# A change to a kernel

A Trainium2 kernel in raw Bass. Each change is traced through the code before it is run; then its result is given, and at the end why.

## The inputs

From the reference program:

~~~python
D_MODEL = 1024
BATCH = 1
SEQ = 256
DEPTH = 2
GRID_W = 64
HEAD_DIM = 64
N_HEADS_TOTAL = D_MODEL // HEAD_DIM
GROUP_HEADS = N_HEADS_TOTAL // 4
GROUP_KV_HEADS = GROUP_HEADS // 2
GQA_GROUP = GROUP_HEADS // GROUP_KV_HEADS
MIX_WIDTH = 4 * GROUP_HEADS * HEAD_DIM
ROPE_THETA = 10000.0
NORM_EPS = 1e-6
Q_BLOCK = 128
NEG_INF = -1e30
NA_WIN_ROWS = 8
NA_WIN_COLS = 16
MLA_Q_RANK = D_MODEL // 4
MLA_KV_RANK = D_MODEL // 8
MLA_NOPE = HEAD_DIM
MLA_ROPE = HEAD_DIM // 2
MLA_V = HEAD_DIM
SW_WINDOW = 128
D_FF = 2816
CONV_W = 3
SPLIT_SIZES = (
    GROUP_HEADS * HEAD_DIM, GROUP_HEADS * HEAD_DIM, GROUP_HEADS * HEAD_DIM,
    MLA_Q_RANK, MLA_KV_RANK, MLA_ROPE,
    GROUP_HEADS * HEAD_DIM, GROUP_KV_HEADS * HEAD_DIM, GROUP_KV_HEADS * HEAD_DIM,
    GROUP_HEADS * HEAD_DIM, GROUP_KV_HEADS * HEAD_DIM, GROUP_KV_HEADS * HEAD_DIM,
)
IN_COLS = sum(SPLIT_SIZES)
HEAD_DIM_2 = D_MODEL // 16
SB_HEADS = 6
ML_HEADS = 6
SG_GROUPS = 4
IN_WIDTH = sum(IN_SIZES)
def setup_inputs(seed=0):
    out = dict(first_inputs(seed))
    for name, value in second_inputs(seed + 1).items():
        if name != "x":
            out[name + "_2"] = value
    return out
def setup_inputs(seed=0):
    import zlib
    import numpy as np
    out = dict(_drawn_inputs(seed))
    spreads = {}
    factors = {'mla_q_gain': 2.866,
     'ax_q_gain': 3.139,
     'ax_k_gain': 3.065,
     'sw_sink': 8.0,
     'conv_b': 4.167,
     'norm1_g_2': 4.338,
     'sb_qn_g_2': 8.0,
     'sb_kn_g_2': 8.0,
     'ml_conv_b_2': 8.0,
     'ml_i_b_2': 64.0,
     'sg_vn_g_2': 8.0,
     'sg_b_2': 8.0,
     'out_g_2': 5.346,
     'norm2_g_2': 8.0}
    for name, (base, spread) in spreads.items():
        noise = np.random.default_rng([zlib.crc32(name.encode()), seed]).standard_normal(out[name].shape)
        drawn = base * np.exp(spread * noise) if base else spread * noise
        out[name] = jnp.asarray(drawn.astype(out[name].dtype))
    for name, factor in factors.items():
        out[name] = (out[name] * factor).astype(out[name].dtype)
    return out
~~~

## The kernel

This version passes the check below. Parts that the changes do not touch are left out, as marked.

~~~python
from collections import namedtuple
from contextlib import ExitStack
import numpy as np
import concourse.bass as bass
from concourse import mybir
F32 = mybir.dt.float32
F32R = mybir.dt.float32r
BF16 = mybir.dt.bfloat16
U32 = mybir.dt.uint32
ALU = mybir.AluOpType
ACT = mybir.ActivationFunctionType
AX = mybir.AxisListType.X
P = 128
T = 256
NT = T // P
D = 1024
KD = D // P
L = 2
HD = 64
# ... lines 20 to 28 left out
NF = FF // P
# ... lines 30 to 34 left out
PH = 8
TOPK = 16
NKEY = 128
def plan_of(sizes):
    plan, at = {}, 0
# ... lines 40 to 48 left out
def build(nc, a, out, dbg=None, blocks=(1, 2)):
    with ExitStack() as ctx:
# ... lines 51 to 57 left out
        ARENA_N = 45824
        HT_AT = ARENA_N
        arena_bytes = -(-nc.sbuf_base // 32) * 32
        ARENA = sb("ARENA", [P, ARENA_N + 2 * KD * T])
        part_tensors = {}
        bank = [ctx.enter_context(nc.psum_tensor(f"bank{i}", [P, 512], F32)) for i in range(8)]
        SLOTS = 12
        PIECES, PIECE_N = 8, 2 * 512
        w_loaded = [nc.alloc_semaphore(f"w_loaded{q}") for q in range(PIECES)]
        row_loaded = [nc.alloc_semaphore(f"row_loaded{s}") for s in range(SLOTS)]
        semaphores = {}
        numbers_used = set()
        def S(name):
            if name not in semaphores:
                semaphores[name] = nc.alloc_semaphore(name, row_loaded[-1].num + 1 + len(semaphores))
                numbers_used.add(semaphores[name].num)
            return semaphores[name]
# ... lines 75 to 87 left out
        ident = const("ident")
        def arena(at, n, parts=P):
            assert at + n <= ARENA_N + 2 * KD * T, (at, n)
            return ARENA[0:parts, at:at + n]
        def shaped(at, *shape):
            n = int(np.prod(shape))
            ap = arena(at, n)
            strides = [int(np.prod(shape[i + 1:])) for i in range(len(shape))]
            return view(ap, *zip(strides, shape))
# ... lines 97 to 104 left out
        def mm3(out_ap, w_hi, w_lo, x_hi, x_lo, start, stop):
            mm = nc.tensor.matmul
# ... lines 107 to 133 left out
        def post_norm(turn, done, out_bank, gain, gain_sem, mg, junk):
# ... lines 135 to 137 left out
            def act(act):
                act.wait_ge(*done)
                for t in range(NT):
                    for n in range(2):
                        if n == 1:
                            act.wait_ge(S(tag + "_scaled"), before + 2 * t + 1)
                        nc.scalar.activation(junk[:, 2 * t + n, :], out_bank[t][n][:, :], ACT.Square, scale=D ** -0.5,
                                             accum_out=ss[:, 2 * t + n:2 * t + n + 1]).then_inc(S(tag + "_squares"), 1)
# ... lines 146 to 153 left out
            def dve(dve):
                dve.wait_ge(*done)
# ... lines 156 to 164 left out
                for t in range(NT):
                    dve.wait_ge(S(tag + "_rstd"), before_x + t + 1)
                    nc.vector.scalar_tensor_tensor(X[:, t, :], mg[:, t, :], rstd[:, t:t + 1], X[:, t, :],
                                                   ALU.mult, ALU.add).then_inc(S(tag + "_x"), 1)
# ... lines 169 to 175 left out
        def pre_norm(tag, x_ready, l, which, xn, banks_read=None, first=4, turn=0, late=False):
# ... lines 177 to 180 left out
            def act_squares(act):
                for t in range(NT):
                    if x_ready:
                        act.wait_ge(*x_ready(t))
                    nc.scalar.activation(xn[:, t, :], X[:, t, :], ACT.Square, scale=D ** -0.5,
                                         accum_out=ss[:, t:t + 1]).then_inc(S(tag + "_squares"), 1)
# ... lines 187 to 202 left out
            def dve_low(dve, k0=0, k1=KD):
                for k in range(k0, k1):
                    dve.wait_ge(S(tag + "_hi"), before_k + k + 1)
                    nc.vector.scalar_tensor_tensor(HT_LO[:, k, :], bank[(k + first) % 8][:, 0:T], gain(k), HT_HI[:, k, :],
                                                   ALU.mult, ALU.subtract).then_inc(S(tag + "_lo"), 1)
# ... lines 208 to 228 left out
        def ring_linear(tag, w_view, raw_at, unit_at, chunks, ring):
            n_units = KD * len(chunks)
            def unit(n):
# ... lines 232 to 245 left out
            def high(act, n):
# ... lines 247 to 251 left out
                nc.scalar.copy(unit(n)[0], raw(n)).then_inc(S(tag + "_hi"), 1)
            def low(dve, n):
                dve.wait_ge(S(tag + "_hi"), n + 1)
                nc.vector.tensor_tensor(unit(n)[1], raw(n), unit(n)[0], ALU.subtract).then_inc(S(tag + "_lo"), 1)
# ... lines 256 to 272 left out
        def gated_ffn(tag, l, at, x_low):
# ... lines 274 to 298 left out
            def sp_down_early(sp):
                for s in range(2):
                    load_down(sp, s, s)
                sp.dma_start(arena(conv_at, NF * 8), a["conv_params"][l, :, :]).then_inc(s_("conv_loaded"), 16)
            def sp_rest(sp):
                with sp.Fori(1, NF // 2) as it:
                    for s in range(2):
                        j = it * 2 + s
                        sp.wait_ge(s_("up_lo"), it * 8 + 4 * (s - 1))
                        load_up(sp, j, s)
                        sp.wait_ge(s_("down_lo"), it * 4 + 2 * (s - 1))
                        load_down(sp, j, s)
            def pe_early(pe):
                pe.sem_inc(s_("up_used"), 2)
                pe.sem_inc(s_("down_used"), 2)
            def pe(pe):
                def up(s, j, first=False):
                    pe.wait_ge(s_("ubank_free"), j)
                    for u in range(4):
                        pe.wait_ge(s_("up_lo"), j * 4 + (u - 3))
                        side, half = u // 2, u % 2
# ... lines 320 to 352 left out
            def act_split_up(act, s, j, turn):
                act.wait_ge(s_(f"up_loaded{s}"), turn)
                act.wait_ge(s_("up_used"), j)
                for u in range(4):
                    nc.scalar.copy(up_hi[s][u], up_raw[s][:, u, :]).then_inc(s_("up_hi"), 1)
            def act_split_down(act, s, j, turn):
                act.wait_ge(s_(f"down_loaded{s}"), turn)
                act.wait_ge(s_("down_used"), j)
                for n in range(2):
                    nc.scalar.copy(down_hi[s][n], down_raw[s][:, n, :]).then_inc(s_("down_hi"), 1)
            def act_early(act):
                act.sem_inc(s_("ubank_free"), 2)
# ... lines 365 to 367 left out
            def act(act, fill):
# ... lines 369 to 378 left out
                def gelu(s, j):
                    act.wait_ge(s_("conv_ready"), j)
                    nc.scalar.activation(ge[s], cc[s][:, 0, :], ACT.Gelu_apprx_tanh).then_inc(s_("gelu_ready"), 1)
# ... lines 382 to 410 left out
            def dve_split_down(dve, s, j):
                for n in range(2):
                    dve.wait_ge(s_("down_hi"), j * 2 + (n - 1))
                    nc.vector.tensor_tensor(down_lo[s][n], down_raw[s][:, n, :], down_hi[s][n],
                                            ALU.subtract).then_inc(s_("down_lo"), 1)
# ... lines 416 to 456 left out
            return stage(sp_up_early=sp_up_early, sp_down_early=sp_down_early, sp_rest=sp_rest, pe_early=pe_early, pe=pe, act_early=act_early, act=act,
                         dve_early=dve_early, dve=dve, out_bank=[[bank[2 * t + n] for n in range(2)] for t in range(NT)],
                         done=(s_("down_used"), NF + 2))
# ... lines 460 to 471 left out
        def first_layers():
# ... lines 473 to 501 left out
            xn = shaped(post_gain_at + 2 * D, NT, D)
# ... lines 503 to 527 left out
            def mixing(l):
# ... lines 529 to 598 left out
                def act(act):
# ... lines 600 to 608 left out
                    def lat_squares():
                        act.drain()
                        for t in range(NT):
                            nc.scalar.activation(junk, z[:, t, B_CQ:B_CQ + 256], ACT.Square, accum_out=ssB[:, t:t + 1])
                            act.drain()
                            last = nc.scalar.activation(junk[:, 0:128], z[:, t, B_CKV:B_CKV + 128], ACT.Square,
                                                        accum_out=ssB[:, 2 + t:3 + t])
# ... lines 616 to 641 left out
                    def exps(h):
# ... lines 643 to 698 left out
                def dve(dve):
# ... lines 700 to 751 left out
                    def scaled(h):
# ... lines 753 to 755 left out
                        if masked[h]:
# ... lines 757 to 760 left out
                            add = bias[:, i, :, :] if kind == "na" else const("mask_sw", (T, NT), (1, T))
# ... lines 762 to 771 left out
                    def normalised(h):
# ... lines 773 to 777 left out
                        nc.vector.reciprocal(sums[:, h, :], sums[:, h, :]).then_inc(s_("att_recip"), 1)
# ... lines 779 to 781 left out
                    def low_part(pair):
                        dve.wait_ge(s_("att_hi"), pair + 1)
                        nc.vector.tensor_tensor(HT_LO[:, pair, :], bank[4 + pair % 2][:, 0:T], HT_HI[:, pair, :],
                                                ALU.subtract).then_inc(s_("att_lo"), 1)
# ... lines 786 to 825 left out
                def pe(pe):
# ... lines 827 to 859 left out
                    def scores(h):
# ... lines 861 to 875 left out
                    def turn(h):
# ... lines 877 to 1064 left out
            return ring
        def second_layers(ring):
# ... lines 1067 to 1073 stand in the diff
            heads_at = region(HEADS_AT, *[6 * T] * 4, NT * 384, NT * NH6 * 65, T, 4)
            sb_hi, sb_lo, ml_hi, ml_lo = [view(parts(at, 6 * T), (T, 6), (1, T)) for at in heads_at[0:4]]
            sbv = shaped(heads_at[4], NT, 384)
            vaug = shaped(heads_at[5], NT, NH6, 65)
            m_row, m_rows = ARENA[0:NH6, heads_at[6]:heads_at[6] + T], arena(heads_at[6], T)
            sgb = arena(heads_at[7], 4)
            z_at, qkc_at, qkm_at, sq_at, svg_at, conv_at, ifb_at = region(WQ_AT, NT * Z2, 6 * T, 6 * T, NT * 768, 256, 32, 2)
# ... lines 1081 to 1085 left out
            xn = shaped(XN_AT, NT, D)
# ... lines 1087 to 1116 left out
            def mixing_in(l, ring):
# ... lines 1118 to 1130 left out
                def unit(n):
# ... lines 1132 to 1139 left out
                def high(act, n):
# ... lines 1141 to 1145 left out
                    nc.scalar.copy(unit(n)[0], raw(n)).then_inc(S("in2_hi"), 1)
                def low(dve, n):
                    dve.wait_ge(S("in2_hi"), n + 1)
                    nc.vector.tensor_tensor(unit(n)[1], raw(n), unit(n)[0], ALU.subtract).then_inc(S("in2_lo"), 1)
# ... lines 1150 to 1188 left out
                def sb_high(act, g):
                    act.wait_ge(S("sb_turned"), 6)
                    nc.scalar.copy(sb_hi[:, g, :], bank[4 + g % 3][:, g // 3 * T:(g // 3 + 1) * T]).then_inc(S("sb_high"), 1)
                def sb_low(dve, g):
                    dve.wait_ge(S("sb_high"), 6)
                    nc.vector.tensor_tensor(sb_lo[:, g, :], bank[4 + g % 3][:, g // 3 * T:(g // 3 + 1) * T], sb_hi[:, g, :],
                                            ALU.subtract).then_inc(S("sb_low"), 1)
                def act(act, attend):
                    for n in range(UNITS, n_units):
# ... lines 1198 to 1223 left out
                        if (c, k) == (8, 7):
                            act.wait_ge(S("m_ready"), 1)
                            nc.scalar.activation(row(6), row(6), ACT.Exp, scale=-1.0).then_inc(S("em_ready"), 1)
# ... lines 1227 to 1233 left out
                        if (c, k) == (9, 7):
                            act.wait_ge(S("ml_silu"), 1)
                            nc.scalar.copy(ml_hi, qkm).then_inc(S("ml_high"), 1)
# ... lines 1237 to 1242 left out
                def dve(dve, attend):
# ... lines 1244 to 1256 left out
                    for n in range(UNITS, n_units):
# ... lines 1258 to 1306 left out
                        if (c, k) == (8, 5):
                            dve.drain()
                            tt(row(6), row(4), row(5), ALU.add).then_inc(S("m_ready"), 1)
# ... lines 1310 to 1338 left out
                    tt(ml_lo, qkm, ml_hi, ALU.subtract).then_inc(S("ml_low"), 1)
# ... lines 1340 to 1422 left out
            NPICK = PH * TOPK
            units = [(t, h) for t in range(NT) for h in range(PH)]
# ... lines 1425 to 1431 stand in the diff
            groups = [(0, (0, 2, 4)), (0, (1, 3, 5)), (1, (0, 2)), (1, (1, 3)), (1, (4, 5))]
            N_GROUPS = len(groups)
# ... lines 1434 to 1445 left out
            row_banks = [(bank[0], bank[1]), (bank[2], bank[3])]
# ... lines 1447 to 1450 left out
            HT = [shaped(HT_AT + t * 2 * D, KD, P) for t in range(NT)]
            wq_at = [WQ_AT + h % 4 * 2 * D for h in range(PH)]
            wq_at[4:6] = [UNIT_AT + s * 2 * D for s in (2, 3)]
            gain_row = arena(HT_AT + D, D)
            keysT = shaped(KEYS_AT, PH, 2, NKEY)
            gate_at, picked_at, dots_at, gelu_at, diag_at = region(GATES_AT, T, T, T, T, 4 * P)
            gate = shaped(gate_at, NT, NPICK)
            picked = shaped(picked_at, NT, NPICK).bitcast(U32)
            dots = shaped(dots_at, NT, NPICK)
# ... lines 1460 to 1465 stand in the diff
                pair = lambda at: shaped(at, 2, TOPK)
                return stage(rest=shaped(rest, 2, NKEY), sv=pair(sv), siu=pair(siu).bitcast(U32), si=pair(si),
                             best=arena(best, T), rest2=arena(rest2, T), bv=arena(bv, TOPK), bpu=arena(bpu, TOPK).bitcast(U32),
                             ku=pair(ku).bitcast(U32), kf=pair(kf), idx=pair(idx), number=arena(number, TOPK),
                             eq=shaped(eq_at, 2, TOPK, TOPK))
            choices = [choice(XN_AT + D, HT_AT + 7 * 512), choice(WORK_AT, WORK_AT + 1008)]
            Q_AT = WORK_AT + 1792
            q_ring = [shaped(Q_AT + i * 2 * T, 2, NT, P) for i in range(2)]
            sc = [shaped(Q_AT + 4 * T + (h + PH - 1) % PH * 4 * NKEY, 2, NT, NKEY) for h in range(PH)]
# ... lines 1475 to 1480 stand in the diff
            step_after_row = {1: 2, 17: 3, 21: 4, 25: 5, 29: 6, 33: 7, 49: 8, 65: 9, 81: 10}
            ADD_ROW, SUM_ROW, NORM_ROW, TURN_ROW, TAKE_ROW = 4, 6, 9, 9, 13
            def mixing_out(l, ring, next_loads):
# ... lines 1484 to 1512 left out
                mm = nc.tensor.matmul
# ... lines 1514 to 1524 left out
                def softplus(dve, j):
                    dve.wait_ge(S("sb_log"), j + 1)
                    nc.vector.scalar_tensor_tensor(lg[j], zs[j], 0.0, lg[j], ALU.max, ALU.add).then_inc(S("sb_softplus"), 1)
                def sb_arg(dve, j):
# ... lines 1529 to 1531 left out
                    nc.vector.tensor_tensor(blocks(zs[j], j), sums, blocks(zs[j], j), ALU.subtract).then_inc(S("sb_arg"), 1)
# ... lines 1533 to 1543 left out
                def sb_weight(act, j):
                    act.wait_ge(S("sb_arg"), j + 1)
                    nc.scalar.activation(lg[j], zs[j], ACT.Exp, scale=-1.0).then_inc(S("sb_weight"), 1)
                def score(to, j, i, kb, hi, lo, part):
                    t, heads = groups[j]
                    h = heads[i]
                    side = slice((h % 2) * HD, (h % 2 + 1) * HD)
# ... lines 1551 to 1553 left out
                def two_scores(to, j, hi, lo, done):
# ... lines 1555 to 1560 left out
                    even.then_inc(S(done), 1)
                    odd.then_inc(S(done), 1)
                def last_scores(pe, to, hi, lo, done):
                    for i in range(2):
# ... lines 1565 to 1567 left out
                        if i == 0:
                            last.then_inc(S(done + "_even"), 1)
                            pe.wait_ge(S(done + "_even"), 1)
                    last.then_inc(S(done), 1)
# ... lines 1572 to 1645 left out
                def ml_weight(act, j):
                    t, heads = groups[j]
                    act.wait_ge(S("ml_rows"), j + 1)
                    for i, h in enumerate(heads):
                        for kb in range(t + 1):
                            last = nc.scalar.activation(block(mlw[j], j, i, kb), block(m_bank[j], j, i, kb), ACT.Exp,
                                                        scale=-1.0, bias=acol[:, kb, h:h + 1])
                    last.then_inc(S("ml_weight"), 1)
                def load_wq(sp, h):
                    sp.dma_start(shaped(wq_at[h], 2, D),
# ... lines 1656 to 1662 stand in the diff
                    sp.wait_ge(S("uv_ready"), 1)
                    sp.wait_ge(S("cols_turned"), 1)
                    sp.wait_ge(S("ml_low"), 1)
                    load_wq(sp, 0)
                    sp.dma_start(gain_row, a["norm2_g_2"][l:l + 1, :].broadcast_to([P, D])
                                 ).then_inc(S("x_gain_loaded"), 16)
                    sp.dma_start(arena(KEYS_AT, NSET * NKEY), a["keys_t"][l, :, :]).then_inc(S("keys_loaded"), 16)
                    sp.dma_start(base, a["layer_base"][l, :, :]).then_inc(S("base_loaded"), 16)
                    load_wq(sp, 1)
                    for h in range(2, 6):
                        load_wq(sp, h)
                    for h in range(6, PH):
# ... lines 1675 to 1683 stand in the diff
                        pool.wait_ge(S("x_sums"), t + 1)
# ... lines 1685 to 1691 stand in the diff
                        if i == 6:
                            pool.wait_ge(S("out2_done"), 2 * NT - 1)
                        if i == 8:
                            pool.wait_ge(S("out2_done"), 2 * NT)
                        if i == 0:
                            pool.wait_ge(S("picked_ready"), 1)
                        elif i == 8:
                            pool.wait_ge(S("picked_ready"), 2)
                        elif i % TOPK == 0:
                            pool.wait_ge(S("picked_ready"), i // TOPK + 2)
                        if row_before[i] is None:
                            if i >= FEW:
                                pool.wait_ge(S("q_filled"), len(steps))
                        else:
                            pool.wait_ge(S("row_used"), row_before[i] + 1)
# ... lines 1707 to 1715 stand in the diff
                        for i, h in enumerate(heads):
                            for kb in range(t + 1):
                                last = mm(to[:, h * n:(h + 1) * n], block(w, j, i, kb), v(kb, h), start=(kb == 0),
# ... lines 1719 to 1765 left out
                    def queries(s):
# ... lines 1767 to 1774 left out
                        for side in range(2):
                            w = shaped(wq_at[h] + side * D, KD, P)
                            for k in range(KD):
                                if len(ts) == NT:
                                    to, x = q_bank[:, side * T:(side + 1) * T], view(HT[0][:, k, :], (2 * D, NT), (1, P))
                                    to = view(to, (P, NT), (1, P))
                                else:
                                    at = side * T + ts[0] * P
                                    to, x = q_bank[:, at:at + P], HT[ts[0]][:, k, :]
                                last = mm(to, w[:, k, :], x, start=(k == 0), stop=(k == KD - 1), skip_group_check=True)
                        last.then_inc(S("q_filled"), 1)
                    def key_scores(s):
# ... lines 1787 to 1789 left out
                        if s >= 1:
                            pe.wait_ge(S("sc_taken"), s)
                        for side in range(2):
                            for t in ts:
                                last = mm(key_bank[:, (2 * side + t) * P:(2 * side + t + 1) * P], q_ring[s % 2][:, side, t, :],
                                          keysT[:, h, side, :], start=True, stop=True, skip_group_check=True)
                        last.then_inc(S("sc_filled"), 1)
                    def add_row(i):
                        t, c = rows[i]
# ... lines 1799 to 1808 stand in the diff
                    ml_values(0)
                    ml_values(1)
# ... lines 1811 to 1833 left out
                    turn_y(1)
                    out(1, 0)
# ... lines 1836 to 1845 stand in the diff
                                rows_in_a_loop(i0, count)
                        if i in inside:
# ... lines 1848 to 1855 left out
                def act(act):
# ... lines 1857 to 1876 left out
                    def x_squares(t):
                        for c in range(2):
                            act.wait_ge(S("x_added"), 2 * t + c + 1)
                            cols = slice(c * 512, (c + 1) * 512)
                            nc.scalar.activation(xn[:, t, cols], X[:, t, cols], ACT.Square, scale=D ** -0.5,
                                                 accum_out=xss[:, 2 * t + c:2 * t + c + 1]).then_inc(S("x_squares"), 1)
# ... lines 1883 to 1895 left out
                    def take_scores(s):
# ... lines 1897 to 1902 left out
                        last.then_inc(S("sc_taken"), 1)
                    def gate_exp(u):
                        t, h = units[u]
                        g = gate[:, t, h * TOPK:(h + 1) * TOPK]
                        act.wait_ge(S("gate_arg"), u + 1)
                        nc.scalar.activation(g, g, ACT.Exp, accum_out=gate_sum[:, u:u + 1]).then_inc(S("gate_exp"), 1)
                    def gelu(i):
                        t, c = rows[i]
                        act.wait_ge(S("dots_ready"), i + 1)
# ... lines 1912 to 1933 left out
                    y_root(1)
                    take_queries(1)
# ... lines 1936 to 1942 stand in the diff
                        if i == ADD_ROW:
                            x_squares(1)
# ... lines 1945 to 1948 left out
                        if i - 7 in step_after_row:
                            take_scores(step_after_row[i - 7])
# ... lines 1951 to 1956 stand in the diff
                    def ml_probs(j):
                        dve.wait_ge(S("ml_weight"), j + 1)
                        dve.wait_ge(S("ml_scores"), j + 1)
                        stt(mlw[j], used(ml_bank[j], j), HD ** -0.5, mlw[j], ALU.mult, ALU.mult).then_inc(S("ml_probs"), 1)
                    def y_sums(t):
# ... lines 1962 to 1975 left out
                        v.tensor_scalar(ss, ss, 1.0 / HD, EPS, ALU.mult, ALU.add).then_inc(S("y_sums"), 1)
# ... lines 1977 to 1993 left out
                    def add_mixed(t):
                        for c in range(2):
                            dve.wait_ge(S("out2_done"), 2 * t + c + 1)
                            xx = X[:, t, c * 512:(c + 1) * 512]
                            tt(xx, xx, out_banks[t][c][:, :], ALU.add).then_inc(S("x_added"), 1)
                    def x_sum(t):
                        dve.wait_ge(S("x_squares"), 2 * t + 2)
                        v.tensor_scalar(xss[:, 2 * t:2 * t + 1], xss[:, 2 * t:2 * t + 1], xss[:, 2 * t + 1:2 * t + 2], EPS,
                                        ALU.add, ALU.add).then_inc(S("x_sums"), 1)
                    def normed(t):
# ... lines 2004 to 2006 left out
                        stt(xn[:, t, :], X[:, t, :], x_rstd[:, t:t + 1], gain_row, ALU.mult, ALU.mult
                            ).then_inc(S("x_xn"), 1)
                    def take_x(t):
                        dve.wait_ge(S("x_turned"), 2 * t + 2)
                        tt(HT[t][:, 4:8, :], view(out_banks[t][1][:, :], (P, 4), (1, P)),
# ... lines 2012 to 2025 stand in the diff
                        dve.drain()
                        for side in range(2):
                            v.max_index(w.siu[:, side, 8:16], w.sv[:, side, 8:16], w.rest[:, side, :])
                        v.tensor_tensor(view(w.best, (16, 16), (1, 16)), view(w.sv[:, 0, 0:1], (1, 16), (0, 16)),
# ... lines 2030 to 2036 stand in the diff
                        v.max_index(w.bpu[:, 0:8], w.bv[:, 0:8], w.best)
# ... lines 2038 to 2057 stand in the diff
                        dve.drain()
                        v.tensor_scalar(ku[:, 0, :], bpu, 4, None, ALU.logical_shift_right)
# ... lines 2060 to 2063 left out
                        v.tensor_tensor(eq, view(w.kf[:, 0, c0:c0 + 1], (TOPK, 2), (1, n), (0, TOPK)),
                                        const("iota", (0, 2), (0, n), (1, TOPK)), ALU.is_equal)
                        dve.drain()
                        v.tensor_tensor(eq, eq, view(w.si, (TOPK, 2), (0, n), (1, TOPK)), ALU.mult)
                        dve.drain()
                        v.reduce_sum(idx, eq, AX)
                        dve.drain()
# ... lines 2071 to 2078 stand in the diff
                        dve.wait_ge(S("gate_exp"), u + 1)
                        v.reciprocal(gate_sum[:, u:u + 1], gate_sum[:, u:u + 1])
                        dve.drain()
                        v.tensor_scalar(g, g, gate_sum[:, u:u + 1], None, ALU.mult)
                        dve.drain()
                    def row_dots(i):
                        t, c = rows[i]
                        u = slot[slot_of[i]][:, 0:D]
                        dve.wait_ge(row_loaded[slot_of[i]], l * loads_a_layer(i) + 16 * (in_slot[i] + 1))
                        v.tensor_tensor_reduce(u, u, xn[:, t, :], 1.0, 0.0, ALU.mult, ALU.add, dots[:, t, c:c + 1]
                                               ).then_inc(S("dots_ready"), 1)
                    def diagonal(i):
                        t, c = rows[i]
                        if i % TOPK == 0:
                            normalise(i // TOPK)
                        dve.wait_ge(S("gelu_ready"), i + 1)
                        if i >= N_DIAG:
# ... lines 2096 to 2103 stand in the diff
                    ml_probs(0)
                    ml_probs(1)
# ... lines 2106 to 2127 left out
                    y_sums(1)
                    y_scaled(1)
# ... lines 2130 to 2136 stand in the diff
                            numbers(1)
                        row_dots(i)
                        if i >= 1:
                            diagonal(i - 1)
# ... lines 2141 to 2148 left out
                        u = i // TOPK + AHEAD
                        if i % TOPK == 11 and u < len(units):
                            first_choice(u)
                        if i % TOPK == 15 and u < len(units):
# ... lines 2153 to 2161 stand in the diff
                             suffix_sums=suffix_sums, ml_rows=ml_rows, ml_scores=ml_scores, gates=gates, gated=gated,
                             ml_weight=ml_weight)
# ... lines 2164 to 2238 left out
    before = p[:, None] < p
# ... lines 2240 to 2255 left out
def lay_out(i):
# ... lines 2257 to 2264 left out
    for at in (1696, 1184):
# ... lines 2266 to 2277 left out
    rows = np.stack([window[:, :, 7 - q:11 - q] for q in range(4)], axis=2)
# ... lines 2279 to 2299 left out
def kernel(**inputs):
# ... lines 2301 to 2303 left out
    arrays, args = {}, {}
    for name, v in lay_out(inputs).items():
        arrays[f"in_{name}"] = v
        args[name] = nc.dram_tensor(f"in_{name}", v.shape, mybir.dt.from_np(v.dtype), kind="ExternalInput").ap()
# ... lines 2308 to 2311 left out
~~~

## The check

Each version is built for the chip and then run in the instruction-level simulator with its race detector on. The run must end, and the outputs must be finite and agree with the reference within bounds. A version can fail by a data race, a semaphore race, a deadlock, NaN or inf, wrong values, a read of memory that it has not written, or a refusal by the build. The simulator fills memory that was never written with NaN and refuses most reads of bytes that still belong to an earlier tile.

## Change 1, to the kernel above

~~~diff
--- before.py
+++ after.py
@@ -1067,7 +1067,9 @@
             HEADS_AT, WQ_AT, XN_AT, KEYS_AT, GATES_AT, WORK_AT = 16384, 24576, 32768, 34816, 36864, 38688
             SLOTS_AT = ([UNIT_AT + s * 2 * D for s in (0, 1)] + [HEADS_AT + s * 2 * D for s in range(4)]
                         + [RING_AT + s * 2 * D for s in range(4)] + [UNIT_AT + s * 2 * D for s in (2, 3)])
+            SLOTS_AT += [WQ_AT + s * 2 * D for s in range(4)]
             slot = [arena(at, 2 * D) for at in SLOTS_AT]
+            late_home = [12, 13, 14, 15, 6, 7, 8, 9, 10, 11, 0, 1, 2, 3, 4, 5]
             def region(at, *sizes):
                 starts = [at + sum(sizes[:i]) for i in range(len(sizes))]
                 return starts
@@ -1425,7 +1427,9 @@
             rows = [(t, h * TOPK + k) for t, h in units for k in range(TOPK)]
             AHEAD = 2
             FEW, N_FEW = 10, 110
-            slot_of = [i % FEW if i < N_FEW else (i - N_FEW) % SLOTS for i in range(len(rows))]
+            LATE = NPICK
+            slot_of = [i % FEW if i < N_FEW else (i - N_FEW) % SLOTS if i < LATE else late_home[i % TOPK]
+                       for i in range(len(rows))]
             in_slot = [slot_of[:i].count(slot_of[i]) for i in range(len(rows))]
             row_before = [max([j for j in range(i) if slot_of[j] == slot_of[i]], default=None) for i in range(len(rows))]
             table = a["uv_rows"]
@@ -1460,6 +1464,11 @@
             gelu_dots = shaped(gelu_at, NT, NPICK)
             N_DIAG = 4
             diag = [arena(diag_at + i * P, P) for i in range(N_DIAG)]
+            late_diag = [arena(HT_AT + r * P, P) for r in range(TOPK)]
+            late_dots, late_gelu = dots[:, 1, 0:TOPK], gelu_dots[:, 1, 0:TOPK]
+            gate_raw, gate_now = gate[:, 1, 0:TOPK], gate[:, 1, TOPK:2 * TOPK]
+            picked_next = picked[:, 1, TOPK:2 * TOPK]
+            picked_now = [picked[:, 1, (2 + p) * TOPK:(3 + p) * TOPK] for p in range(2)]
             def choice(at, eq_at):
                 (rest, sv, siu, si, best, rest2, bv, bpu, ku, kf, idx,
                  number) = region(at, 2 * NKEY, 2 * TOPK, 2 * TOPK, 2 * TOPK, T, T, TOPK, TOPK, 2 * TOPK, 2 * TOPK, 2 * TOPK, TOPK)
@@ -1475,6 +1484,9 @@
             base_at, gate_sum_at = region(EXTRA_AT + NCONST2 + P, 16, len(units))
             base = arena(base_at, 1)
             gate_sum = arena(gate_sum_at, len(units))
+            late_sc = shaped(Q_AT + 4 * T + 4 * NKEY, 6, 2, NT, NKEY)
+            scores_now = shaped(HT_AT + TOPK * P, 2, NKEY)
+            first_late = LATE // TOPK
             steps = ([(h, (0,)) for h in range(3)] + [(3, (0, 1))] + [(h, (1,)) for h in range(3)]
                      + [(h, (0, 1)) for h in range(4, PH)])
             step_of = {(t, h): i for i, (h, ts) in enumerate(steps) for t in ts}
@@ -1656,7 +1668,7 @@
                                  a["wq_tiles"][l, 2 * h:2 * h + 2, :, :].rearrange("s p n -> p s n")
                                  ).then_inc(S(f"wq_loaded{h}"), 16)
                 def loads_a_layer(i):
-                    return 16 * slot_of.count(slot_of[i])
+                    return 16 * slot_of[:LATE].count(slot_of[i])
                 def sp(sp):
                     sp.wait_ge(S("in2_used"), KD * len(in_chunks))
                     sp.wait_ge(S("sb_turned"), 6)
@@ -1675,9 +1687,9 @@
                         sp.wait_ge(S("q_filled"), step_of[1, h - 4] + 1)
                         load_wq(sp, h)
                     if next_loads:
-                        sp.wait_ge(S("row_used"), 250)
+                        sp.wait_ge(S("row_used"), LATE + 10)
                         next_loads(sp, 0, PIECES // 2)
-                        sp.wait_ge(S("row_used"), 252)
+                        sp.wait_ge(S("row_used"), LATE + 12)
                         next_loads(sp, PIECES // 2, PIECES)
                 def pool(pool):
                     def x_root(t):
@@ -1685,7 +1697,7 @@
                         nc.gpsimd.tensor_tensor(x_rstd[:, t:t + 1], xss[:, 2 * t:2 * t + 1], HALF[:, 0:1], ALU.pow
                                                 ).then_inc(S("x_rstd"), 1)
                     x_root(0)
-                    for i, (t, c) in enumerate(rows):
+                    for i, (t, c) in enumerate(rows[:LATE + TOPK]):
                         if i == 2:
                             pool.wait_ge(S("sb_values"), N_GROUPS)
                             pool.wait_ge(S("ml_values"), N_GROUPS)
@@ -1707,9 +1719,26 @@
                         nc.gpsimd.indirect_dma_start(
                             out=slot[slot_of[i]], out_offset=None, in_=table[:, :],
                             in_offset=bass.IndirectOffsetOnAxis(ap=picked[:, t, c:c + 1], axis=0)
-                        ).then_inc(row_loaded[slot_of[i]], 16)
+                        ).then_inc(row_loaded[slot_of[i]] if i < LATE else S(f"late_loaded{i % TOPK}"), 16)
                         if i == SLOTS + SUM_ROW - 3:
                             x_root(1)
+                    def late_rows(unit):
+                        now = picked_now[unit % 2]
+                        pool.wait_ge(S("late_numbers"), 1)
+                        pool.sem_inc(S("late_numbers"), -1)
+                        nc.gpsimd.tensor_copy(now, picked_next)
+                        pool.drain()
+                        for r in range(TOPK):
+                            pool.wait_ge(S("slot_free"), 1)
+                            pool.sem_inc(S("slot_free"), -1)
+                            nc.gpsimd.indirect_dma_start(
+                                out=slot[late_home[r]], out_offset=None, in_=table[:, :],
+                                in_offset=bass.IndirectOffsetOnAxis(ap=now[:, r:r + 1], axis=0)
+                            ).then_inc(S(f"late_loaded{r}"), 16)
+                    with pool.Fori(0, (len(units) - first_late - 2) // 2):
+                        late_rows(first_late + 1)
+                        late_rows(first_late + 2)
+                    late_rows(len(units) - 1)
                 def pe(pe):
                     def values(to, n, j, w, v):
                         t, heads = groups[j]
@@ -1799,10 +1828,10 @@
                         pe.wait_ge(S("diagonals_waiting"), 1)
                         nc.tensor.sem_inc(S("diagonals_waiting"), -1)
                         for n in range(2):
-                            last = mm(row_banks[t][n][:, :], diag[i % N_DIAG],
+                            last = mm(row_banks[t][n][:, :], diag[i % N_DIAG] if i < LATE else late_diag[i % TOPK],
                                       slot[slot_of[i]][:, D + n * 512:D + (n + 1) * 512],
                                       start=(c == 0), stop=(c == NPICK - 1), skip_group_check=True)
-                        last.then_inc(S("row_used"), 1)
+                        last.then_inc(S("slot_free") if LATE <= i < len(rows) - TOPK else S("row_used"), 1)
                     sb_scores(pe, 2)
                     sb_values(0)
                     sb_values(1)
@@ -1836,10 +1865,10 @@
                     out(1, 1)
                     def rows_in_a_loop(i0, count):
                         with nc.tensor.Fori(0, count):
-                            for i in range(i0, i0 + SLOTS):
+                            for i in range(i0, i0 + TOPK):
                                 add_row(i)
-                    looped = [(132, 10)]
-                    inside = [i for i0, count in looped for i in range(i0, i0 + count * SLOTS)]
+                    looped = [(LATE + TOPK, len(units) - first_late - 2)]
+                    inside = [i for i0, count in looped for i in range(i0, i0 + count * TOPK)]
                     for i in range(len(rows)):
                         for i0, count in looped:
                             if i == i0:
@@ -1936,7 +1965,18 @@
                     take_scores(1)
                     take_y(1)
                     gate_exp(0)
-                    for i in range(len(rows)):
+                    def late_gelus(done, args=None, scores=None):
+                        for r in range(TOPK):
+                            act.wait_ge(S("dots_ready"), done + (r + 1))
+                            nc.scalar.activation(late_gelu[:, r:r + 1], late_dots[:, r:r + 1], ACT.Gelu_apprx_tanh
+                                                 ).then_inc(S("late_gelu"), 1)
+                            if r == 4 and args is not None:
+                                act.wait_ge(S("gate_arg"), args)
+                                nc.scalar.activation(gate_raw, gate_raw, ACT.Exp,
+                                                     accum_out=gate_sum[:, first_late:first_late + 1]).then_inc(S("gate_exp"), 1)
+                            if r == 9 and scores is not None:
+                                nc.scalar.copy(scores_now, scores).then_inc(S("scores_now"), 1)
+                    for i in range(LATE):
                         gelu(i)
                         if i == 3:
                             gate_exp(1)
@@ -1951,6 +1991,11 @@
                         u = i // TOPK + 1
                         if i % TOPK == 1 and AHEAD <= u < len(units):
                             gate_exp(u)
+                    n_late = len(units) - first_late
+                    with act.Fori(0, n_late - 2) as it:
+                        late_gelus(it * TOPK + LATE, it + (first_late + 2), late_sc[:, it, :, 1, :])
+                    late_gelus(LATE + TOPK * (n_late - 2), len(units))
+                    late_gelus(LATE + TOPK * (n_late - 1))
                 def dve(dve):
                     v = nc.vector
                     tt, stt = v.tensor_tensor, v.scalar_tensor_tensor
@@ -2012,14 +2057,15 @@
                            view(x_gain(4), (1, 4), (0, P)), ALU.mult).then_inc(S("ht_dve"), 1)
                     def first_choice(u):
                         t, h = units[u]
-                        w = choices[u >= AHEAD]
                         dve.wait_ge(S("sc_taken"), step_of[t, h] + 1)
+                        first_choice_of(choices[u >= AHEAD], [sc[h][:, side, t, :] for side in range(2)])
+                    def first_choice_of(w, scores):
                         for side in range(2):
-                            v.max(w.sv[:, side, 0:8], sc[h][:, side, t, :])
+                            v.max(w.sv[:, side, 0:8], scores[side])
                         dve.drain()
                         for side in range(2):
-                            v.max_index(w.siu[:, side, 0:8], w.sv[:, side, 0:8], sc[h][:, side, t, :])
-                            v.match_replace(w.rest[:, side, :], w.sv[:, side, 0:8], sc[h][:, side, t, :], -3e38)
+                            v.max_index(w.siu[:, side, 0:8], w.sv[:, side, 0:8], scores[side])
+                            v.match_replace(w.rest[:, side, :], w.sv[:, side, 0:8], scores[side], -3e38)
                         dve.drain()
                         for side in range(2):
                             v.max(w.sv[:, side, 8:16], w.rest[:, side, :])
@@ -2030,7 +2076,8 @@
                                         view(w.sv[:, 1, 0:1], (0, 16), (1, 16)), ALU.add)
                         dve.drain()
                     def best_eight(u):
-                        w = choices[u >= AHEAD]
+                        best_eight_of(choices[u >= AHEAD])
+                    def best_eight_of(w):
                         v.max(w.bv[:, 0:8], w.best)
                         v.tensor_copy(view(w.si, (1, 2 * TOPK)), view(w.siu, (1, 2 * TOPK)))
                         dve.drain()
@@ -2038,20 +2085,25 @@
                     def next_eight(u):
                         t, h = units[u]
                         w = choices[u >= AHEAD]
+                        next_eight_of(w)
+                        if u <= first_late:
+                            gate_args(w, gate[:, t, h * TOPK:(h + 1) * TOPK])
+                        dve.drain()
+                    def next_eight_of(w):
                         v.match_replace(w.rest2, w.bv[:, 0:8], w.best, -3e38)
                         dve.drain()
                         v.max(w.bv[:, 8:16], w.rest2)
                         dve.drain()
                         v.max_index(w.bpu[:, 8:16], w.bv[:, 8:16], w.rest2)
-                        v.tensor_scalar(gate[:, t, h * TOPK:(h + 1) * TOPK], w.bv, w.bv[:, 0:1], None, ALU.subtract
-                                        ).then_inc(S("gate_arg"), 1)
-                        dve.drain()
+                    def gate_args(w, to):
+                        v.tensor_scalar(to, w.bv, w.bv[:, 0:1], None, ALU.subtract).then_inc(S("gate_arg"), 1)
                     def second_choice(u):
                         best_eight(u)
                         next_eight(u)
                     def numbers(u, c0=0, n=TOPK):
                         t, h = units[u]
-                        w = choices[u >= AHEAD]
+                        numbers_of(choices[u >= AHEAD], picked[:, t, h * TOPK + c0:h * TOPK + c0 + n], c0, n)
+                    def numbers_of(w, to, c0=0, n=TOPK, done="picked_ready"):
                         ku, kf, idx = [view(x[:, 0, c0:c0 + 1], (TOPK, 2), (1, n)) for x in (w.ku, w.kf, w.idx)]
                         bpu, number = w.bpu[:, c0:c0 + n], w.number[:, c0:c0 + n]
                         eq = view(w.eq[:, 0, 0:1, 0:1], (n * TOPK, 2), (TOPK, n), (1, TOPK))
@@ -2071,8 +2123,7 @@
                         v.scalar_tensor_tensor(number, idx[:, 0, :], float(NKEY), idx[:, 1, :], ALU.mult, ALU.add)
                         dve.wait_ge(S("base_loaded"), 16)
                         dve.drain()
-                        v.tensor_scalar(picked[:, t, h * TOPK + c0:h * TOPK + c0 + n], number, base, None, ALU.add
-                                        ).then_inc(S("picked_ready"), 1)
+                        v.tensor_scalar(to, number, base, None, ALU.add).then_inc(S(done), 1)
                     def normalise(u):
                         t, h = units[u]
                         g = gate[:, t, h * TOPK:(h + 1) * TOPK]
@@ -2096,8 +2147,39 @@
                             dve.wait_ge(S("row_used"), i - N_DIAG + 1)
                         v.tensor_scalar(diag[i % N_DIAG], ident, gelu_dots[:, t, c:c + 1], gate[:, t, c:c + 1],
                                         ALU.mult, ALU.mult).then_inc(S("diagonals_waiting"), 1)
+                    def late_unit(loads, exps, choose=True, numbered=True):
+                        w = choices[1]
+                        for r in range(TOPK):
+                            u = slot[late_home[r]][:, 0:D]
+                            dve.wait_ge(S(f"late_loaded{r}"), loads)
+                            v.tensor_tensor_reduce(u, u, xn[:, 1, :], 1.0, 0.0, ALU.mult, ALU.add, late_dots[:, r:r + 1]
+                                                   ).then_inc(S("dots_ready"), 1)
+                            if r == 0:
+                                dve.wait_ge(S("gate_exp"), exps)
+                                v.reciprocal(gate_sum[:, first_late:first_late + 1], gate_sum[:, first_late:first_late + 1])
+                                dve.drain()
+                                v.tensor_scalar(gate_now, gate_raw, gate_sum[:, first_late:first_late + 1], None, ALU.mult)
+                                dve.drain()
+                            else:
+                                late_diagonal(r - 1)
+                            if r == 3 and numbered:
+                                gate_args(w, gate_raw)
+                                numbers_of(w, picked_next, done="late_numbers")
+                            if r == 11 and choose:
+                                dve.wait_ge(S("scores_now"), 1)
+                                dve.sem_inc(S("scores_now"), -1)
+                                first_choice_of(w, [scores_now[:, side, :] for side in range(2)])
+                            if r == 15 and choose:
+                                best_eight_of(w)
+                                next_eight_of(w)
+                        late_diagonal(TOPK - 1)
+                        dve.sem_inc(S("late_gelu"), -TOPK)
+                    def late_diagonal(r):
+                        dve.wait_ge(S("late_gelu"), r + 1)
+                        v.tensor_scalar(late_diag[r], ident, late_gelu[:, r:r + 1], gate_now[:, r:r + 1],
+                                        ALU.mult, ALU.mult).then_inc(S("diagonals_waiting"), 1)
                     def add_out(t):
-                        dve.wait_ge(S("row_used"), (t + 1) * NPICK)
+                        dve.wait_ge(S("row_used"), (LATE, LATE + TOPK)[t])
                         for n in range(2):
                             xx = X[:, t, n * 512:(n + 1) * 512]
                             v.tensor_tensor(xx, xx, row_banks[t][n][:, :], ALU.add)
@@ -2130,7 +2212,7 @@
                     take_y(1)
                     next_eight(0)
                     numbers(0, 8, 8)
-                    for i in range(len(rows)):
+                    for i in range(LATE):
                         if i == 4:
                             first_choice(1)
                             second_choice(1)
@@ -2153,9 +2235,14 @@
                             second_choice(u)
                         if i % TOPK == 3 and AHEAD <= u - 1 < len(units):
                             numbers(u - 1)
-                        if i == NPICK + 4:
-                            add_out(0)
-                    diagonal(len(rows) - 1)
+                    diagonal(LATE - 1)
+                    dve.wait_ge(S("sc_taken"), len(steps))
+                    n_late = len(units) - first_late
+                    with dve.Fori(0, n_late - 2) as it:
+                        late_unit(it * 16 + 16, it + (first_late + 1))
+                    late_unit(16 * (n_late - 1), len(units) - 1, choose=False)
+                    add_out(0)
+                    late_unit(16 * n_late, len(units), choose=False, numbered=False)
                     add_out(NT - 1)
                 return stage(load_out=load_out, sp=sp, pool=pool, pe=pe, act=act, dve=dve, scaled=scaled, softplus=softplus,
                              sb_arg=sb_arg, magnitudes=magnitudes, logs=logs, sb_weight=sb_weight, sb_scores=sb_scores,
~~~

### Trace

1. Hunks in order.
- `SLOTS_AT` gains four slots at `WQ_AT`, and `late_home` is new.
- `LATE = 128`; `slot_of` changes from row 128 on.
- New arenas: `late_diag` and `scores_now` in the HT area, `late_dots`, `late_gelu`, `gate_raw`, `gate_now`, `picked_next`, `picked_now`, `late_sc`; `first_late = 8`.
- `loads_a_layer` counts rows below 128; SP's `row_used` waits become 138 and 140.
- Pool: 144 unrolled rows, then `late_rows` in a loop. New semaphores are `late_loaded0..15`, `late_numbers`, `slot_free`.
- PE: `late_diag`, `slot_free`, a loop of 6 x 16 rows.
- ACT: `late_gelus`, with `late_gelu` and `scores_now`.
- DVE: helpers split, `late_unit` looped, `add_out(0)` moved.

2. Slots. Rows 110..127 use slots 0..11, then 0..5. Late r=0..3 use 12..15, r=4..9 use 6..11, r=10..15 use 0..5. For row 128 `row_before` is None and Pool waits `q_filled` at `len(steps)` = 3+1+3+4 = 11, so every read of the query weights in `WQ_AT` is over. Row 132 (slot 6) follows row 116 and waits for 117; row 143 (slot 5) follows 127 and waits for 128. Slots 12..15 span 24576..32768 and end at `XN_AT`. `row_loaded` has 12 entries, and rows from 128 use `late_loaded` instead, so no index exceeds it.

3. Numbers for unit 8. Pool waits `picked_ready` at 128//16+2 = 10. Unit 0 increments twice, so unit 8 gives the tenth. DVE produces it at i=115, since u-1 = 8 there. `first_choice(9)` runs at 123 and `second_choice(9)` at 127. `u <= first_late` skips unit 9's gate arguments, which `late_unit` issues at r==3.

4. HT reuse. `late_diag` takes HT_AT..+2048, which is `HT[0]` and `gain_row`; `scores_now` takes +2048..+2304, inside `HT[1]`. The choice scratch at +3584 lies outside. Could PE still be reading HT? DVE waits `sc_taken` 11 before the first late diagonal, and ACT itself took the last scores, which depend on the finished queries. `gain_row` is read only by `normed` on DVE, earlier in order.

5. `late_sc`: unit 10 is h=2, whose scores lie at (2+7)%8 = 1, that is 4*NKEY past Q_AT+4T. Trips 0..5 give h=2..7 at 1..6, contiguous, and index 1 selects t=1. The copied operand is [P,2,128] with a register offset on the free axis. Partition remains dim 0, as the Trainium skill's SBUF page requires. Whether this builder takes such an index on an ACT operand is not shown by a printed use.

6. Row semaphores. PE increments `slot_free` for rows 128..239: 16 unrolled plus 6 trips of 144..159, 112 in all. Pool consumes three trips of two units (9..14) and unit 15: 7*16 = 112. PE frees in r order and Pool refills in r order, so each token names the right slot. Several tokens may stand at once, but one engine increments in order; `diagonals_waiting` works identically in form. The accumulate flags hold: row 128 has c==0 with start, the looped rows have neither flag, and row 255 has stop.

7. Gates, first trip (unit 8): `gate_exp` wait 9, supplied by ACT at i=113. DVE copies `gate_raw` into `gate_now` and drains before r==3 overwrites `gate_raw`, giving `gate_arg` 10. ACT waits it+10 = 10 after r==4. Middle trip it=3 (unit 11): exps 12, args 13. Unit 14: exps 15, args 16. Unit 15: exps 16. DVE's waits at r==0 cover ACT's earlier in-place exp and `gate_sum` write.

8. Does the subtract on `late_gelu` collide with ACT? DVE waits up to 16, then applies -16, then issues the next unit's row 0. ACT's next increment needs that row's `dots_ready` (144+1 for the second trip), so it follows the subtraction. `scores_now` is likewise raised at r==9 only after the next trip's tenth dot, which DVE issues after lowering it and finishing its reads.

9. Deadlock inside a trip. DVE at r==11 needs `scores_now`. ACT gives it after gelu 9, which needs dot 10, already issued. ACT's `gate_arg` wait after gelu 4 needs DVE's r==3, which itself needs gelu 2 only. `late_diagonal(4)` needs gelu 4, issued before ACT's wait. No cycle.

10. `late_diag[r]` overwrite: the next unit's diagonal needs its gelu, its dot, `late_loaded{r}`, the DMA, and the token from PE's finished row r. That chain protects the diagonal and the slot. `late_loaded{r}` goes 16, 32, ... 128 with one DMA in flight each; DVE waits 16..96, 112, 128.

11. Picks. DVE raises `late_numbers`; Pool copies `picked_next` to `picked_now`, drains, then issues DMAs. The skill warns that Pool instructions do not order the Q7 cores; its PSUM page says a drain waits for the engine to go idle, and `pool.drain()` stands between. DVE rewrites `picked_next` for the next unit at r==3, after loads 0..3 that follow the copy. `picked_now[1]` is rewritten for unit 11 only after unit 10's r==3, when all unit 9 loads have landed. Values stay near 2*16384, exact in fp32.

12. Choice scratch: in a loop trip `next_eight_of` ends without a drain, but the next trip drains at r==0 before r==3 reads `bv` and `bpu`. `numbers_of` also drains before reading `bpu`. Its last read of `si` precedes r==15, which refills it.

13. End. `row_used` reaches 128, then rises from row 240 on, to 144. SP's 138 means r=0..9 are done, so slots 6..11 are free; 140 adds slots 0 and 1. The old limits 250 and 252 left slots 10 and 11 unfinished, so these release more. `add_out(0)` waits 128 and reads banks 0 and 1 while PE writes banks 2 and 3. Any hidden consumer of an old `row_used` total cannot be judged from the print.

14. Twenty semaphore names are added; the total used per stage is hidden, against the 256 that the skill states. Resetting between layers is done in unseen lines; existing names such as `row_used` have layer-free waits, so names made through `S` appear to share that reset.

15. Weighing. No printed line yields a race, a hang or a wrong value. The riskiest new access is Pool's refill of a slot PE is reading, closed by `pool.wait_ge(S("slot_free"), 1)` with PE's completion increment. Remaining risk is the build (semaphore count, register index) and the token-style semaphores. The forecast is that the version will pass.

Verdict before the run: it passes the check (chance of passing: 73 in 100).

### Result

The version failed with a semaphore race.

~~~text
SemaphoreRace: Pool (I-11898) drains, which waits for semaphore $156 late_loaded0 to reach 144, the software DGE's count for the DMAs it queued on it, but the semaphore is at 16 after being decremented or cleared without a dma_reset: on hardware Pool is still waiting (dma_reset the semaphore before clearing it).
~~~

## Trying a fix

Pool's `pool.drain()` in `late_rows` expects `late_loaded0` at 144. One layer queues eight DMAs there, row 128 and units 9 to 15: 128. The next layer's row 128 makes 144, while the semaphore stands at 16. So it was zeroed between layers, likely in left-out lines that clear the names made through `S`, but the software DGE's count was not. The line set off is `S(f"late_loaded{i % TOPK}")`; step 14 took that reset to be harmless. `row_loaded` lies outside `S`, and its waits carry `l * loads_a_layer(i)`. One repair is uncleared semaphores and cumulative waits for all sixteen late homes. Extending `row_loaded` to sixteen slots gives both with few new numbers; each late wait then adds the earlier layers' loads and the same slot's rows below 128.

~~~diff
--- before.py
+++ after.py
@@ -65,5 +65,5 @@
         PIECES, PIECE_N = 8, 2 * 512
         w_loaded = [nc.alloc_semaphore(f"w_loaded{q}") for q in range(PIECES)]
-        row_loaded = [nc.alloc_semaphore(f"row_loaded{s}") for s in range(SLOTS)]
+        row_loaded = [nc.alloc_semaphore(f"row_loaded{s}") for s in range(SLOTS + 4)]
         semaphores = {}
         numbers_used = set()
@@ -1669,5 +1669,5 @@
                                  ).then_inc(S(f"wq_loaded{h}"), 16)
                 def loads_a_layer(i):
-                    return 16 * slot_of[:LATE].count(slot_of[i])
+                    return 16 * slot_of.count(slot_of[i])
                 def sp(sp):
                     sp.wait_ge(S("in2_used"), KD * len(in_chunks))
@@ -1720,5 +1720,5 @@
                             out=slot[slot_of[i]], out_offset=None, in_=table[:, :],
                             in_offset=bass.IndirectOffsetOnAxis(ap=picked[:, t, c:c + 1], axis=0)
-                        ).then_inc(row_loaded[slot_of[i]] if i < LATE else S(f"late_loaded{i % TOPK}"), 16)
+                        ).then_inc(row_loaded[slot_of[i]], 16)
                         if i == SLOTS + SUM_ROW - 3:
                             x_root(1)
@@ -1735,5 +1735,5 @@
                                 out=slot[late_home[r]], out_offset=None, in_=table[:, :],
                                 in_offset=bass.IndirectOffsetOnAxis(ap=now[:, r:r + 1], axis=0)
-                            ).then_inc(S(f"late_loaded{r}"), 16)
+                            ).then_inc(row_loaded[late_home[r]], 16)
                     with pool.Fori(0, (len(units) - first_late - 2) // 2):
                         late_rows(first_late + 1)
@@ -2152,5 +2152,6 @@
                         for r in range(TOPK):
                             u = slot[late_home[r]][:, 0:D]
-                            dve.wait_ge(S(f"late_loaded{r}"), loads)
+                            loaded_before = l * loads_a_layer(LATE + r) + 16 * in_slot[LATE + r]
+                            dve.wait_ge(row_loaded[late_home[r]], loads + loaded_before)
                             v.tensor_tensor_reduce(u, u, xn[:, 1, :], 1.0, 0.0, ALU.mult, ALU.add, late_dots[:, r:r + 1]
                                                    ).then_inc(S("dots_ready"), 1)
~~~

Every row DMA now counts on a semaphore that carries over between layers, so the drain's count and the value agree. Slot 0 has 13 early and 8 late loads, 336 a layer, and its late waits start at 224. Each refill still follows the wait on the slot's previous load through `row_used` or `slot_free`. The base of the `S` numbers rises by four, while this stage drops sixteen names. Left-out uses of `row_loaded` and other faults in the second layer remain the risk. Chance of passing: 82 in 100.

The patched version passed the check.

The run bears out the semaphore fix; it was not run on a chip. The patch cures the fault, adds no wait and keeps the loops and late homes, at the price of four more numbers outside `S`. That a left-out line does the clearing stays a guess. "Each refill still follows the wait on the slot's previous load through `row_used` or `slot_free`" is false across layers: `row_before` looks back within one layer only, so the first load of each slot in a layer has none. Rows 128 to 131, for example, wait for `q_filled` instead.

## Why change 1 failed

The deciding rule comes from the message: the count that the software DGE keeps for the DMAs it queued on a semaphore survives a decrement or clear without a `dma_reset`, and once another such DMA is queued on it, the next `pool.drain()` waits for that count.

Before the change the printed row loads from Pool counted only on `row_loaded`, allocated outside `S` and awaited cumulatively over the layers, so value and queued count stayed together.

By the message a chip's Pool would still be waiting, so a hang; this was not run on a chip.

The trace in hindsight. Step 14 went wrong. It wrote that names made through `S` "appear to share that reset" and treated this as reassurance, without asking what a reset does to a semaphore that Pool DMAs increment. Step 10 counted `late_loaded{r}` to 128 within one layer only. Step 11 read `pool.drain()` only as a fence for the copy into `picked_now`, not as a wait that covers queued DMAs. Step 15's "No printed line yields a race" fell with them: the printed increment on `S(f"late_loaded{i % TOPK}")` was part of the one reported.

The printed code held the contrast: the wait on `row_loaded` has the term `l * loads_a_layer(i)`, and the late waits had none. The other printed load semaphores made by `S`, such as `wq_loaded{h}` and `base_loaded`, are incremented by DMAs from `sp`, not from Pool.

Step 13 was also incomplete: under the old slots a `row_used` of 252 left rows 252 to 255 open, which are slots 10, 11, 0 and 1, not 10 and 11 alone.

To carry over. When DMAs issued from Pool count on a semaphore, check whether it is cleared or decremented, between layers or anywhere else, without a `dma_reset`, and carry its queued count past that point, through the next DMA queued on it, up to the Pool drain that follows that DMA.
